# A change to a kernel

A Trainium2 kernel in raw Bass. Each change is traced through the code before it is run; then its result is given, and at the end why.

## The inputs

From the reference program:

~~~python
D_MODEL = 1024
BATCH = 1
SEQ = 1024
DEPTH = 2
CHUNK = 64
Q_BLOCK = 128
HEAD_DIM = 64
EPS = 1e-5
NEG = -1e30
A_HEADS = 4
A_V_DIM = 2 * HEAD_DIM
B_HEADS = 4
B_KV_HEADS = 2
B_GROUP = B_HEADS // B_KV_HEADS
B_WINDOW = 128
B_WIN_CHUNKS = B_WINDOW // CHUNK
C_HEADS = 4
N_ALIBI = A_HEADS + B_HEADS
D_MIX = A_HEADS * A_V_DIM + B_HEADS * HEAD_DIM + C_HEADS * HEAD_DIM
D_FF = 4 * D_MODEL
SPLIT_SIZES = (
    A_HEADS * 2 * HEAD_DIM,
    A_HEADS * 2 * HEAD_DIM,
    A_HEADS * A_V_DIM,
    B_HEADS * HEAD_DIM,
    B_KV_HEADS * HEAD_DIM,
    B_KV_HEADS * HEAD_DIM,
    C_HEADS * HEAD_DIM,
    C_HEADS * HEAD_DIM,
    C_HEADS * HEAD_DIM,
    C_HEADS,
)
D_IN = sum(SPLIT_SIZES)
kernel_name = "hybrid_diff_swa_sink_fox_block"
_drawn_inputs = setup_inputs
def setup_inputs(seed: int = 0) -> dict:
    key = jax.random.key(seed)
    ks = jax.random.split(key, 13)
    nrm = jax.random.normal
    f32 = jnp.float32
    x = nrm(ks[0], (BATCH, SEQ, D_MODEL), f32)
    w_in = nrm(ks[1], (DEPTH, D_MODEL, D_IN), f32) * D_MODEL ** -0.5
    a_lambda = 0.1 * nrm(ks[2], (DEPTH, 4, HEAD_DIM), f32)
    a_subln = 1.0 + 0.02 * nrm(ks[3], (DEPTH, A_V_DIM), f32)
    b_sinks = 0.5 * nrm(ks[4], (DEPTH, B_HEADS), f32)
    c_fbias = 3.0 + 0.5 * nrm(ks[5], (DEPTH, C_HEADS), f32)
    w_out = nrm(ks[6], (DEPTH, D_MIX, D_MODEL), f32) * D_MIX ** -0.5
    g_mix = 1.0 + 0.02 * nrm(ks[7], (DEPTH, D_MODEL), f32)
    g_mlp = 1.0 + 0.02 * nrm(ks[8], (DEPTH, D_MODEL), f32)
    w_up = nrm(ks[9], (DEPTH, D_MODEL, D_FF), f32) * D_MODEL ** -0.5
    w_down = nrm(ks[10], (DEPTH, D_FF, D_MODEL), f32) * D_FF ** -0.5
    g_final = 1.0 + 0.02 * nrm(ks[11], (D_MODEL,), f32)
    return {"x": x, "w_in": w_in, "a_lambda": a_lambda, "a_subln": a_subln, "b_sinks": b_sinks,
            "c_fbias": c_fbias, "w_out": w_out, "g_mix": g_mix, "g_mlp": g_mlp,
            "w_up": w_up, "w_down": w_down, "g_final": g_final}
def setup_inputs(seed=0):
    import zlib
    import numpy as np
    out = dict(_drawn_inputs(seed))
    spreads = {}
    factors = {'a_subln': 4.618, 'b_sinks': 37.517, 'g_final': 23.147, 'c_fbias': 22.976, 'g_mlp': 4.792}
    for name, (base, spread) in spreads.items():
        noise = np.random.default_rng([zlib.crc32(name.encode()), seed]).standard_normal(out[name].shape)
        drawn = base * np.exp(spread * noise) if base else spread * noise
        out[name] = __import__('jax').numpy.asarray(drawn.astype(out[name].dtype))
    for name, factor in factors.items():
        out[name] = (out[name] * factor).astype(out[name].dtype)
    return out
~~~

## The kernel

This version passes the check below. Parts that the changes do not touch are left out, as marked.

~~~python
import math
from contextlib import ExitStack
import numpy as np
import concourse.bass as bass
from concourse import mybir
F32 = mybir.dt.float32
F32R = mybir.dt.float32r
ALU = mybir.AluOpType
ACT = mybir.ActivationFunctionType
AX = mybir.AxisListType
P = 128
BANK = 512
KB = 1024
def hybrid_encoder(nc, x, w_in, a_lambda, a_subln, b_sinks, c_fbias, w_out, g_mix, g_mlp,
                   w_up, w_down, g_final, out):
    _, S, D = x.shape
    DEPTH = w_in.shape[0]
    HD = a_lambda.shape[2]
    AH, BH, CH = 4, b_sinks.shape[1], c_fbias.shape[1]
# ... lines 20 to 23 left out
    NC = D // P
    NQ = S // P
    GROUPS = F // D
    assert (S, D, HD, F) == (1024, 1024, 64, 4096) and NC == 8 and NQ == 8
    PAIRS = 8
    SPLIT = 1 + 3 * (PAIRS - 1) + 1
    NPART = SPLIT - 1
    NOUT = NC
    NSLAB = SPLIT + NOUT + GROUPS * 2 * NC
    OFF_AK = AH * 2 * HD
    OFF_AV = 2 * OFF_AK
    OFF_BQ = OFF_AV + AH * 2 * HD
# ... lines 36 to 52 left out
    CREDIT = 2
    SLOPE_A = [2.0 ** (-8.0 * (2 * h + 1) / (AH + BH)) for h in range(AH)]
    SLOPE_B = [2.0 ** (-8.0 * (2 * h + 2) / (AH + BH)) for h in range(BH)]
# ... lines 56 to 62 left out
    class Run:
        def __init__(self, groups, parity):
# ... lines 65 to 74 left out
            at = 0
# ... lines 76 to 111 left out
    x_rows = x[0].rearrange("(b p) d -> p b d", p=P)
    out_rows = out[0].rearrange("(b p) d -> p b d", p=P)
    x_saved = nc.dram_tensor("x_saved", (P, NC * S), F32, kind="Internal").ap()
    with ExitStack() as ctx:
# ... lines 116 to 118 left out
        def place(name, shape, offset, dtype=F32):
            return nc.alloc_sbuf_tensor_at(name, shape, dtype, offset=base + offset)
        W_AT, H_AT, PART_AT, PROBS_AT, PT_AT = 0, 20 * KB, 84 * KB, 132 * KB, 148 * KB
        TMP_AT, RMS_AT, GATE_AT, X_AT, T_AT = 156 * KB, 160 * KB, 164 * KB, 168 * KB, 200 * KB
        w_raw = place("w_raw", [P, NC, P], W_AT)
        w_hi = place("w_hi", [P, 2, NC, P], W_AT + 4 * KB, F32R)
        w_lo = place("w_lo", [P, 2, NC, P], W_AT + 12 * KB, F32R)
        h_hi = place("h_hi", [P, NC, S], H_AT, F32R)
        h_lo = place("h_lo", [P, NC, S], H_AT + 32 * KB, F32R)
        q_hi = place("q_hi", [P, 2, S], PART_AT, F32R)
        q_lo = place("q_lo", [P, 2, S], PART_AT + 8 * KB, F32R)
        k_hi = place("k_hi", [P, 2, S], PART_AT + 16 * KB, F32R)
        k_lo = place("k_lo", [P, 2, S], PART_AT + 24 * KB, F32R)
        v_parts = place("v_parts", [P, 2, NQ, 2, P], PART_AT + 32 * KB, F32R)
        probs = place("probs", [P, 4, S], PROBS_AT)
        pt_hi = place("pt_hi", [P, NQ, P], PT_AT, F32R)
        pt_lo = place("pt_lo", [P, NQ, P], PT_AT + 4 * KB, F32R)
        mix_hi = place("mix_hi", [P, NC, S], PART_AT, F32R)
        mix_lo = place("mix_lo", [P, NC, S], PART_AT + 32 * KB, F32R)
        u_hi = place("u_hi", [P, NC, S], PART_AT, F32R)
# ... lines 139 to 152 stand in the diff
        def small(name, shape, dtype=F32):
            t = place(name, shape, cursor[0], dtype)
            cursor[0] += (4 * int(np.prod(shape[1:])) + 31) // 32 * 32
            assert base + cursor[0] <= nc.sbuf_usable_end
            return t
        ident = small("ident", [P, P])
        ones = small("ones", [P, 1])
        far = small("far", [P, S])
        near = small("near", [P, 2 * P])
        causal = small("causal", [P, P])
        NPAR = (2 * DEPTH + 1) * NC
        param = small("param", [P, 64])
        mix_gain = small("mix_gain", [P, DEPTH * NC])
        q_scale = small("q_scale", [P, PAIRS])
        slope = small("slope", [P, 16])
        neg_slope = small("neg_slope", [P, 16])
        sink_raw = small("sink_raw", [P, DEPTH * BH])
        sink = small("sink", [P, DEPTH * 4])
        neg_lam = small("neg_lam", [P, DEPTH])
# ... lines 172 to 177 stand in the diff
        sink_exp = small("sink_exp", [P, 8])
        inv_sum = small("inv_sum", [P, 8])
        lam_ratio = small("lam_ratio", [P, 8])
        o_sq = small("o_sq", [P, AH * NQ])
        o_inv = small("o_inv", [P, AH * NQ])
        o_sq_now = small("o_sq_now", [P, 2 * NQ])
        slope_now = small("slope_now", [P, 4])
        wait_slot = small("wait_slot", [P, 1])
        cum_q = small("cum_q", [P, NQ * CH])
        par_raw = place("par_raw", [64, P], TMP_AT)
        ps = [ctx.enter_context(nc.psum_tensor(f"ps{i}", [P, 2 * BANK], F32)) for i in range(4)]
        w_loaded = sem("w_loaded")
        w_hi_done = sem("w_hi_done")
        w_split = sem("w_split")
        slab_done = sem("slab_done")
        evacuated = sem("evacuated")
        x_loaded = [sem(f"x_loaded{i}") for i in range(4)]
        x_turned = sem("x_turned")
        x_ready = sem("x_ready")
        squared = sem("squared")
        sq_added = sem("sq_added")
        h_hi_done = sem("h_hi_done")
        h_split = sem("h_split")
        ss_done = sem("ss_done")
        rms_done = sem("rms_done")
# ... lines 203 to 218 left out
        scores_read = sem("scores_read")
# ... lines 220 to 228 left out
        pt_split = sem("pt_split")
# ... lines 230 to 238 left out
        mix_split = sem("mix_split")
        setup_pool = sem("setup_pool")
        setup_dve = sem("setup_dve")
        setup_act = sem("setup_act")
        setup_pe = sem("setup_pe")
        par_loaded = sem("par_loaded")
        bc_loaded = sem("bc_loaded")
        out_done = sem("out_done")
        block = ctx.enter_context(nc.Block())
        def w_dram(matrix, l):
            return matrix[l].rearrange("(c p) n -> p c n", p=P)
        def slab_no(region, m, j):
            return 2 * m + j + (SPLIT if region else 0)
        def ring_free(region, m, j):
            if region and isinstance(m, int) and m == 0:
                return SPLIT + CREDIT
# ... lines 255 to 264 stand in the diff
                for g in (g_mix, g_mlp):
                    sp.dma_start(par_raw[r:r + NC, :], g[l].rearrange("(c p) -> c p", p=P)).then_inc(par_loaded, 16)
                    r += NC
# ... lines 268 to 277 stand in the diff
                    sp.dma_start(dst, src).then_inc(w_loaded, 16)
# ... lines 279 to 285 stand in the diff
                    if c0 is None:
                        at = OFF_BQ + (HD if s == SPLIT - 1 else 0)
                        parts = [(w_raw[:, :, g * HD:(g + 1) * HD],
                                  win[:, :, at + 2 * HD * g:at + 2 * HD * g + HD]) for g in range(2)]
# ... lines 290 to 297 stand in the diff
                    load_proj(s)
                wo = w_dram(w_out, l).rearrange("p c (m j n) -> m j p c n", j=2, n=P)
                for j in range(2):
                    load(l, SPLIT + j, halves(wo[0, j]))
                half = NC // 2
                for i in range(2):
                    sp.wait_ge(y_turned, NC * l + half * (i + 1))
                    sp.dma_start(xt[:, half * i:half * (i + 1)].rearrange("p c s -> p (c s)"),
                                 x_saved[:, half * S * i:half * S * (i + 1)]).then_inc(x_back[i], 16)
                with sp.Fori(1, NOUT // 2) as m:
                    for j in range(2):
                        load(l, slab_no(1, m, j), halves(wo[m, j]))
# ... lines 310 to 318 left out
            for i in range(4):
                w = D // 4
                sp.wait_ge(rows_done, 2 * (i + 1))
                sp.dma_start(out_rows[:, :, i * w:(i + 1) * w], rows[:, :, i * w:(i + 1) * w]).then_inc(out_done, 16)
            sp.wait_ge(out_done, 4 * 16)
        @block.gpsimd
        def _(pool):
            pool.memset(par_raw[:], 0.0).then_inc(setup_pool, 1)
            pool.memset(ident[:], 0.0).then_inc(setup_pool, 1)
            pool.memset(causal[:], 0.0).then_inc(setup_pool, 1)
            pool.iota(far[:], [[-1, S]], base=S - P, channel_multiplier=1,
                      allow_small_or_imprecise_dtypes=True).then_inc(setup_pool, 1)
            pool.iota(near[:], [[-1, 2 * P]], base=P, channel_multiplier=1,
                      allow_small_or_imprecise_dtypes=True).then_inc(setup_pool, 1)
            pool.wait_ge(setup_pool, 5)
            pool.affine_select(out=ident[:], in_=ident[:], compare_op=ALU.not_equal, fill=1.0, base=0,
                               pattern=[[-1, P]], channel_multiplier=1).then_inc(setup_pool, 1)
            pool.affine_select(out=causal[:], in_=causal[:], compare_op=ALU.is_ge, fill=NEG, base=0,
                               pattern=[[-1, P]], channel_multiplier=1).then_inc(setup_pool, 1)
            def add_squares(n0, c, slot):
                pool.wait_ge(squared, n0 + (c + 1))
                if isinstance(c, int) and c == 0:
                    nc.gpsimd.tensor_tensor(sq_sum[:], ring[slot][:], ones[:, 0:1].to_broadcast([P, S]),
                                            ALU.mult).then_inc(sq_added, 1)
                else:
                    pool.wait_ge(sq_added, n0 + (c + CREDIT))
                    nc.gpsimd.tensor_tensor(sq_sum[:], sq_sum[:], ring[slot][:], ALU.add).then_inc(sq_added, 1)
# ... lines 346 to 354 stand in the diff
                    nc.gpsimd.tensor_tensor(o, o, o_inv[:, n * NQ:(n + 1) * NQ].unsqueeze(2).to_broadcast([P, NQ, P]),
                                            ALU.mult).then_inc(o_scaled, 1)
                norm_squares(2 * NC * l + NC)
                norm_squares(2 * NC * l + 2 * NC)
        @block.scalar
        def _(act):
            def split_w(l, region, m, j):
                act.wait_ge(w_loaded, 32 * NSLAB * l + 32 * slab_no(region, m, j) + 32)
                act.wait_ge(slab_done, NSLAB * l + ring_free(region, m, j))
                nc.scalar.activation(w_hi[:, j], w_raw[:], ACT.Copy).then_inc(w_hi_done, 1)
            def prepare(n0, gain, c, slot):
                act.wait_ge(sq_added, n0 + c + 1)
                nc.scalar.activation(ring[slot][:], xt[:, c], ACT.Square).then_inc(squared, 1)
# ... lines 368 to 386 stand in the diff
                    nc.scalar.activation(w_hi[:, j], w_raw[:], ACT.Copy).then_inc(w_hi_done, 1)
# ... lines 388 to 399 stand in the diff
                g_in, g_tmp = cum[96:P], gate_tmp[96:P]
                bias = param[96:P, bass.ds(l + (NPAR + DEPTH), 1)]
                nc.scalar.activation(g_tmp, g_in, ACT.Abs, bias=bias)
                act.drain()
# ... lines 404 to 409 stand in the diff
                part_high(2, k_hi[:, 0])
                def spread_out(head, n, p):
                    act.wait_ge(cum_ps, 5 * l + n)
                    nc.scalar.activation(o_out[:, B0 + head % 2], ps[p][:], ACT.Copy, scale=-1.0).then_inc(cum_out, 1)
                act.wait_ge(x_spilled, 16 * l + 16)
                spread_out(0, 1, 3)
                act.wait_ge(cum_ps, 5 * l + 2)
                nc.scalar.activation(cum_q[:].rearrange("p (b h) -> p b h", h=CH),
                                     ps[2][:, 0:NQ * 32].rearrange("p (b h) -> p b h", h=32)[:, :, 32 - CH:32],
                                     ACT.Copy).then_inc(cum_out, 1)
                split_proj(5, 1)
                spread_out(1, 3, 2)
                def values_high(pair, slot):
                    act.wait_ge(v_turned, (PAIRS - 1) * l + pair + 1)
                    nc.scalar.activation(v_parts[:, slot, :, 0], ps[1][:].rearrange("p (b d) -> p b d", d=P),
                                         ACT.Copy).then_inc(part_hi, 1)
                values_high(0, 0)
                def forget_bias(t, run, s0):
# ... lines 428 to 433 left out
                    nc.scalar.activation(probs[:, t % 4, 0:i * P], o_out[:, B0 + j, 0:i * P], ACT.Identity,
                                         bias=cum_q[:, i * CH + h:i * CH + h + 1]).then_inc(bias_done, 1)
                def probs_hi(s0, t, b0, blocks, wide):
                    if wide is not None:
                        act.wait_ge(first_turned, WIDE * l + wide + 1)
                        nc.scalar.activation(pt_hi[:, 0:NQ // 2], ps[2][:, 0:BANK].rearrange("p (b q) -> p b q", q=P),
                                             ACT.Copy).then_inc(first_hi, 1)
                        b0, blocks = NQ // 2, blocks - NQ // 2
                    act.wait_ge(turned, s0 + (t + 1 + CREDIT))
                    nc.scalar.activation(pt_hi[:, b0:b0 + blocks],
                                         ps[2][:, b0 * P:(b0 + blocks) * P].rearrange("p (b q) -> p b q", q=P),
                                         ACT.Copy).then_inc(pt_hi_done, 1)
                def store_o(s0, t, pair, grp, i, j, n):
                    act.wait_ge(o_summed, s0 + (t + 1))
                    sums = BANK * (t % 2) + 2 * P
                    if grp == "B":
                        for k in range(2):
                            at = i * P + (pair - B0) * HD
# ... lines 452 to 457 left out
                    at = i * P + (0 if j is None else HD * j)
                    o = ps[3][:, sums:sums + w]
                    inv = inv_sum[:, n % 8:n % 8 + 1]
                    if j is None:
                        nc.scalar.activation(ps[3][:, sums + P:sums + 2 * P], o, ACT.Square, scale=inv,
                                             accum_out=o_sq_now[:, t:t + 1])
                    nc.scalar.activation(o_out[:, pair, at:at + w], o, ACT.Copy, scale=inv).then_inc(o_stored, 1)
                def exponentials(m0, n, width, sl, sink_at=None):
                    act.wait_ge(max_done, m0 + (n + 1))
                    e = nc.scalar.activation(probs[:, n % 4, 0:width], probs[:, n % 4, 0:width], ACT.Exp,
                                             bias=neg_max[:, n % 8:n % 8 + 1], scale=sl,
                                             accum_out=row_sum[:, n % 8:n % 8 + 1])
                    if sink_at is not None:
                        e = nc.scalar.activation(sink_exp[:, n % 8:n % 8 + 1], sink[:, bass.ds(sink_at, 1)], ACT.Exp,
                                                 bias=neg_max[:, n % 8:n % 8 + 1], scale=sl)
                    e.then_inc(exp_done, 1)
                def attend(run, s0, m0, w0, pair0, slab0):
                    if run is RUN_C or run is RUN_CB:
                        forget_bias(0, run, s0)
                    for t in range(run.n + 2):
# ... lines 478 to 482 left out
                        def exp_of(k):
# ... lines 484 to 488 left out
                            else:
                                at = 2 * (pair0 + pp) + k + (j or 0)
# ... lines 491 to 528 left out
                for n, c in enumerate(MIX_CHUNK):
                    act.wait_ge(y_turned, NC * l + n + 1)
                    nc.scalar.activation(mix_hi[:, c], ps[2 + n % 2][:], ACT.Copy,
                                         scale=mix_gain[:, bass.ds(NC * l + c, 1)]).then_inc(mix_hi_done, 1)
                def prepared(n0, gain, m_slab, m, j, n_slab):
                    act.wait_ge(evacuated, NSLAB * l + n_slab + (1 + CREDIT))
# ... lines 535 to 539 left out
                def hidden(g, m, j):
                    act.wait_ge(evacuated, NSLAB * l + slab_no(1, NC * g + m + NC // 2, j) + (1 + CREDIT))
                    nc.scalar.activation(ring[j][:], ring[j][:], ACT.Square)
                    act.drain()
                    nc.scalar.activation(u_hi[:, 2 * m + j], ring[j][:], ACT.Copy).then_inc(relu_sq, 1)
# ... lines 545 to 574 left out
                down(GROUPS - 1, NC // 2 - 1, True)
            for c in range(NC):
                if c == 0:
                    act.wait_ge(evacuated, NSLAB * DEPTH + CREDIT)
                    act.wait_ge(sq_added, 2 * NC * DEPTH + NC)
                    nc.scalar.activation(ring[1][:], xt[:, NC - 1], ACT.Square).then_inc(squared, 1)
                if c == 4:
                    root_mean_square(2 * DEPTH + 1)
                if c >= 2:
                    act.wait_ge(y_turned, NC * DEPTH + c - 1)
                nc.scalar.activation(turn_in[c % 2], xt[:, c], ACT.Copy,
                                     scale=param[:, 2 * DEPTH * NC + c:2 * DEPTH * NC + c + 1]).then_inc(y_ready, 1)
# ... lines 587 to 592 stand in the diff
                for j, s in enumerate((s_lo, s_hi)):
                    V.memset(slope[:, 2 * q + j:2 * q + j + 1], s)
                    V.memset(neg_slope[:, 2 * q + j:2 * q + j + 1], -s)
                    V.memset(q_scale[j * HD:(j + 1) * HD, q:q + 1], HD ** -0.5 / s)
            V.memset(mix_gain[:], 1.0)
            dve.wait_ge(setup_pool, 5)
            for t in (far, near):
                V.scalar_tensor_tensor(out=t[:], in0=t[:], scalar=-1.0, in1=t[:], op0=ALU.mult, op1=ALU.min)
            V.drain()
            for t, w in ((far, S), (near, 2 * P)):
# ... lines 603 to 642 stand in the diff
            def result(l, region, m, j):
                dve.wait_ge(slab_done, NSLAB * l + slab_no(region, m, j) + (1 + CREDIT))
                return ps[j][:]
            def h_low(n0, gain, c):
                dve.wait_ge(h_hi_done, n0 + c + 1)
                V.scalar_tensor_tensor(out=h_lo[:, c], in0=xt[:, c], scalar=param[:, bass.ds(gain, 1)],
                                       in1=h_hi[:, c].bitcast(F32), op0=ALU.mult, op1=ALU.subtract).then_inc(h_split, 1)
            def invert_rms(n):
                dve.wait_ge(rms_done, n)
# ... lines 652 to 661 stand in the diff
                def part_low(s, lo, hi, src):
                    dve.wait_ge(part_hi, NPART * l + s)
                    V.tensor_tensor(lo, src, hi.bitcast(F32), ALU.subtract).then_inc(split_done, 1)
                def evacuate(s, pair, kind, p):
                    dve.wait_ge(slab_done, NSLAB * l + s + (1 + CREDIT))
                    if kind:
                        dve.wait_ge(split_done, NPART * l + (s - 1))
                    if kind == 0:
                        e = V.scalar_tensor_tensor(out=part[:], in0=ps[p][:], scalar=q_scale[:, bass.ds(pair, 1)],
                                                   in1=inv_rms[:], op0=ALU.mult, op1=ALU.mult)
                    else:
                        e = V.tensor_tensor(part[:], ps[p][:], inv_rms[:], ALU.mult)
# ... lines 674 to 682 stand in the diff
                dve.wait_ge(slab_done, NSLAB * l + 1 + CREDIT)
                V.tensor_tensor(cum[96:P], ps[0][96:P], inv_rms[96:P], ALU.mult).then_inc(evacuated, 1)
                dve.wait_ge(gate_log, l + 1)
                g_in, g_tmp = cum[96:P], gate_tmp[96:P]
                V.tensor_scalar(g_in, g_in, param[96:P, bass.ds(l + (NPAR + DEPTH), 1)], 0.0, ALU.add, ALU.min)
                V.drain()
                V.tensor_tensor(g_tmp, g_in, g_tmp, ALU.subtract)
# ... lines 690 to 695 stand in the diff
                evacuate(2, 0, 1, 0)
                split_proj(4, 0)
                part_low(2, k_lo[:, 0], k_hi[:, 0], part[:])
                evacuate(3, 0, 2, 1)
                split_proj(5, 1)
                values_low(3, 0)
                def probs_lo(s0, t, b0, blocks, wide):
                    if wide is not None:
                        dve.wait_ge(first_hi, WIDE * l + wide + 1)
                        V.tensor_tensor(pt_lo[:, 0:NQ // 2], ps[2][:, 0:BANK].rearrange("p (b q) -> p b q", q=P),
                                        pt_hi[:, 0:NQ // 2].bitcast(F32), ALU.subtract).then_inc(first_split, 1)
                        b0, blocks = NQ // 2, blocks - NQ // 2
                    dve.wait_ge(pt_hi_done, s0 + (t + 1))
                    V.tensor_tensor(pt_lo[:, b0:b0 + blocks],
                                    ps[2][:, b0 * P:(b0 + blocks) * P].rearrange("p (b q) -> p b q", q=P),
                                    pt_hi[:, b0:b0 + blocks].bitcast(F32), ALU.subtract).then_inc(pt_split, 1)
                def biased_max(s0, m0, t, back, n, width, bias, sc, sink_at=None, p0=0):
# ... lines 713 to 715 left out
                    at = n % 8
                    V.tensor_tensor_reduce(out=probs[:, n % 4, 0:width], in0=ps[0][:, p0:p0 + width], in1=bias, scale=1.0,
                                           scalar=-3e38, op0=ALU.add, op1=ALU.max, accum_out=row_max[:, at:at + 1])\
                        .then_inc(scores_read, 1)
                    V.drain()
# ... lines 721 to 727 left out
                def combine(m0, n, width):
# ... lines 729 to 731 left out
                    V.drain()
                    V.tensor_scalar(lam_ratio[:, c:c + 1], inv_sum[:, c + 1:c + 2], row_sum[:, c:c + 1],
                                    neg_lam[:, bass.ds(l, 1)], ALU.mult, ALU.mult)
                    V.drain()
                    V.scalar_tensor_tensor(out=probs[:, s, 0:width], in0=probs[:, s + 1, 0:width],
                                           scalar=lam_ratio[:, c:c + 1], in1=probs[:, s, 0:width],
                                           op0=ALU.mult, op1=ALU.add).then_inc(combined, 1)
                def invert_sum(m0, n, maps, with_sink):
                    dve.wait_ge(exp_done, m0 + (n + maps))
                    c = slice(n % 8, n % 8 + maps)
                    if with_sink:
                        V.tensor_tensor(row_sum[:, c], row_sum[:, c], sink_exp[:, c], ALU.add)
                        V.drain()
                    V.reciprocal(inv_sum[:, c], row_sum[:, c]).then_inc(combined, 1)
                def sum_values(s0, t, grp):
                    dve.wait_ge(pv_done, s0 + (t + 1))
                    maps, w = (2 if grp == "B" else 1), (P if grp == "A" else HD)
                    at = BANK * (t % 2)
# ... lines 750 to 752 left out
                def attend(run, s0, m0, w0, pair0, slab0):
                    for t in range(run.n + 2):
# ... lines 755 to 757 left out
                        def max_of(k):
# ... lines 759 to 763 left out
                            elif grp == "B":
                                at = 2 * (pair0 + pp) + k
# ... lines 766 to 853 left out
                def down(g, m, last):
                    for j in range(2):
# ... lines 856 to 858 left out
                        if last and not (isinstance(m, int) and j == 1):
                            dve.wait_ge(h_hi_done, 2 * NC * l + 2 * m + (2 * NC + j + 1))
                            V.scalar_tensor_tensor(out=h_lo[:, 2 * m + j], in0=xt[:, 2 * m + j],
                                                   scalar=param[:, bass.ds(2 * NC * l + 2 * m + (2 * NC + j), 1)],
                                                   in1=h_hi[:, 2 * m + j].bitcast(F32), op0=ALU.mult,
                                                   op1=ALU.subtract).then_inc(h_split, 1)
# ... lines 865 to 879 left out
            V.drain()
            for c in range(NC):
                dve.wait_ge(y_turned, NC * DEPTH + c + 1)
                V.tensor_tensor(rows[:, :, c * P:(c + 1) * P], ps[FINAL_PS[c % 3]][:].rearrange("p (b d) -> p b d", d=P),
                                rms_col[:].unsqueeze(2).to_broadcast([P, NQ, P]), ALU.mult).then_inc(rows_done, 1)
        @block.tensor
        def _(pe):
            def products(region, m, j, l, hi, lo, ready, count, between=None):
                pe.wait_ge(w_split, NSLAB * l + slab_no(region, m, j) + (1 + CREDIT))
                pe.wait_ge(evacuated, NSLAB * l + ring_free(region, m, j))
# ... lines 890 to 900 left out
            def turn(src, dst, count, done):
                for b in range(count):
                    tr = nc.tensor.transpose(dst[:, b * P:(b + 1) * P], src[:, b * P:(b + 1) * P], ident[:])
                tr.then_inc(done, 1)
            def sum_squares(n):
                pe.wait_ge(sq_added, NC * n + (NC + CREDIT))
                for b in range(NQ):
                    mm = nc.tensor.matmul(ps[2][:, b:b + 1], sq_sum[:, b * P:(b + 1) * P], ones[:], start=True, stop=True)
                mm.then_inc(ss_done, 1)
            def spread_rms(n):
                pe.wait_ge(rms_inverted, n)
                for b in range(NQ):
                    mm = nc.tensor.matmul(ps[2][:, b * P:(b + 1) * P], rms_col[:, b:b + 1].to_broadcast([P, P]), ident[:],
                                          start=True, stop=True)
                mm.then_inc(rms_spread, 1)
            pe.sem_inc(slab_done, CREDIT)
# ... lines 917 to 933 stand in the diff
                        for t in range(S // BANK):
                            mm = nc.tensor.matmul(ps[p][:, bass.ts(t, BANK)], w[:, j, c], h[:, c, bass.ts(t, BANK)],
                                                  start=(c == 0 and n == 0), stop=(c == NC - 1 and n == 2))
                    if c == NC - 1:
                        mm.then_inc(slab_done, 1)
                def project(s):
                    pe.wait_ge(w_split, NSLAB * l + s + (1 + CREDIT))
                    pe.wait_ge(evacuated, NSLAB * l + s - 1 + CREDIT)
                    if s:
                        pe.wait_ge(h_split, h_count)
                    for c in range(NC):
                        if s == 1 and c == NC // 2:
                            spread_rms(2 * l + 1)
                        if s == 0:
                            pe.wait_ge(h_split, 2 * NC * l + c + 1)
                        piece(s, s % 2, s % 2, c)
                def spread(head, p):
                    pick = ident[96:P, F_ROW + head:F_ROW + head + 1].to_broadcast([32, P])
                    for t in range(S // BANK):
# ... lines 953 to 961 stand in the diff
                spread(0, 3)
                for b in range(NQ):
                    tr = nc.tensor.transpose(ps[2][:, b * 32:(b + 1) * 32], cum[96:P, b * P:(b + 1) * P],
                                             ident[96:P, 96:P])
                tr.then_inc(cum_ps, 1)
                project(3)
                pe.wait_ge(cum_out, 5 * l + 2)
                spread(1, 2)
                pe.wait_ge(evacuated, NSLAB * l + (4 + CREDIT))
                turn(part, ps[1], NQ, v_turned)
                def scores(m0, n, qs, ks, i, j, k0, width, p0, read):
                    pe.wait_ge(scores_read, m0 + (read + CREDIT))
# ... lines 974 to 981 left out
                def turn_probs(s0, t, slots, b0, blocks, early, ready, count):
                    pe.wait_ge(ready, count)
                    pe.wait_ge(pt_split, s0 + (t + (0 if early else 1)))
                    for k, slot in enumerate(slots):
                        for b in range(blocks):
                            at = (b0 + k * blocks + b) * P
                            tr = nc.tensor.transpose(ps[2][:, at:at + P], probs[:, slot, b * P:(b + 1) * P], ident[:])
                            if blocks > NQ // 2 and b == NQ // 2 - 1:
                                tr.then_inc(first_turned, 1)
                    tr.then_inc(turned, 1)
                def values(s0, t, slot, b0, k0, blocks, cols, wide):
                    if wide is None:
                        pe.wait_ge(pt_split, s0 + (t + 2))
# ... lines 995 to 997 left out
                    at = BANK * (t % 2)
                    for k, (e0, e1) in enumerate(cols):
                        w = e1 - e0
                        o = ps[3][:, at:at + 2 * w]
                        for b in range(blocks):
                            if b == NQ // 2:
                                pe.wait_ge(pt_split, s0 + (t + 2))
# ... lines 1005 to 1155 left out
~~~

## The check

Each version is built for the chip and then run in the instruction-level simulator with its race detector on. The run must end, and the outputs must be finite and agree with the reference within bounds. A version can fail by a data race, a semaphore race, a deadlock, NaN or inf, wrong values, a read of memory that it has not written, or a refusal by the build. The simulator fills memory that was never written with NaN and refuses most reads of bytes that still belong to an earlier tile.

## Change 1, to the kernel above

~~~diff
--- before.py
+++ after.py
@@ -139,14 +139,15 @@
         u_lo = place("u_lo", [P, NC, S], PART_AT + 32 * KB, F32R)
         rows = place("rows", [P, NQ, D], PART_AT)
         ring = [place("ring0", [P, S], PT_AT), place("ring1", [P, S], PT_AT + 4 * KB)]
+        first_sq = place("first_sq", [P, NQ, S], PART_AT + 32 * KB)
         turn_in = [probs[:, 0], probs[:, 1]]
         gate_tmp = place("gate_tmp", [P, S], PT_AT)
         sq_sum = place("sq_sum", [P, S], TMP_AT)
         part = place("part", [P, S], TMP_AT)
         inv_rms = place("inv_rms", [P, S], RMS_AT)
         cum = place("cum", [P, S], GATE_AT)
-        lam_raw = place("lam_raw", [P, DEPTH * 4 * HD], GATE_AT)
-        lam_prod_place = place("lam_prod", [P, DEPTH * 2 * HD], RMS_AT)
+        lam_raw = place("lam_raw", [P, DEPTH * 4 * HD], PT_AT + 4 * KB)
+        lam_prod_place = place("lam_prod", [P, DEPTH * 2 * HD], PT_AT + 6 * KB)
         o_out = place("o_out", [P, PAIRS, S], X_AT)
         xt = place("xt", [P, NC, S], X_AT)
         cursor = [T_AT]
@@ -172,6 +173,7 @@
         lam_dot = small("lam_dot", [P, DEPTH * 2])
         eps = small("eps", [P, 1])
         rms_col = small("rms_col", [P, NQ])
+        row_sq = small("row_sq", [P, NQ])
         row_max = small("row_max", [P, 8])
         neg_max = small("neg_max", [P, 8])
         row_sum = small("row_sum", [P, 8])
@@ -255,10 +257,7 @@
             return slab_no(region, m, j) - 1 + CREDIT
         @block.sync
         def _(sp):
-            def load_x(i):
-                w = D // 4
-                sp.dma_start(rows[:, :, i * w:(i + 1) * w], x_rows[:, :, i * w:(i + 1) * w]).then_inc(x_loaded[i], 16)
-            load_x(0)
+            sp.dma_start(rows[:, :, 0:D // 4], x_rows[:, :, 0:D // 4]).then_inc(x_loaded[0], 16)
             sp.wait_ge(setup_pool, 1)
             r = 0
             for l in range(DEPTH):
@@ -268,10 +267,6 @@
             sp.dma_start(par_raw[r:r + NC, :], g_final.rearrange("(c p) -> c p", p=P)).then_inc(par_loaded, 16)
             sp.dma_start(par_raw[NPAR:NPAR + DEPTH, :], a_subln).then_inc(par_loaded, 16)
             sp.dma_start(par_raw[NPAR + DEPTH:NPAR + 2 * DEPTH, F_ROW:P], c_fbias).then_inc(par_loaded, 16)
-            sp.dma_start(lam_raw[:], a_lambda.rearrange("(o l) k d -> o (l k d)", o=1).to_broadcast([P, DEPTH * 4 * HD])).then_inc(bc_loaded, 16)
-            sp.dma_start(sink_raw[:], b_sinks.rearrange("(o l) h -> o (l h)", o=1).to_broadcast([P, DEPTH * BH])).then_inc(bc_loaded, 16)
-            for i in range(1, 4):
-                load_x(i)
             def load(l, s, parts):
                 sp.wait_ge(w_split, NSLAB * l + s + CREDIT)
                 for dst, src in parts:
@@ -279,7 +274,7 @@
             def halves(src):
                 h = NC // 2
                 return [(w_raw[:, h:NC], src[:, h:NC]), (w_raw[:, 0:h], src[:, 0:h])]
-            with sp.Fori(0, DEPTH) as l:
+            for l in range(DEPTH):
                 win = w_dram(w_in, l)
                 def load_proj(s):
                     c0 = PROJ_COLS[s]
@@ -290,8 +285,11 @@
                     else:
                         parts = halves(win[:, :, c0:c0 + P])
                     load(l, s, parts)
-                for s in range(2):
-                    load_proj(s)
+                load_proj(0)
+                if l == 0:
+                    sp.dma_start(lam_raw[:], a_lambda.rearrange("(o l) k d -> o (l k d)", o=1).to_broadcast([P, DEPTH * 4 * HD])).then_inc(bc_loaded, 16)
+                    sp.dma_start(sink_raw[:], b_sinks.rearrange("(o l) h -> o (l h)", o=1).to_broadcast([P, DEPTH * BH])).then_inc(bc_loaded, 16)
+                load_proj(1)
                 sp.wait_ge(h_split, 2 * NC * l + NC)
                 sp.dma_start(x_saved, xt[:].rearrange("p c s -> p (c s)")).then_inc(x_spilled, 16)
                 for s in range(2, SPLIT):
@@ -346,9 +344,8 @@
             def norm_squares(n0):
                 for c in range(NC):
                     add_squares(n0, c, c % 2)
-            pool.sem_inc(sq_added, CREDIT)
-            norm_squares(0)
-            with pool.Fori(0, DEPTH) as l:
+            pool.sem_inc(sq_added, NC + CREDIT)
+            for l in range(DEPTH):
                 pool.wait_ge(o_inv_done, l + 1)
                 for n in range(AH):
                     o = o_out[:, n].rearrange("p (b e) -> p b e", e=P)
@@ -368,19 +365,33 @@
                 nc.scalar.activation(h_hi[:, c], xt[:, c], ACT.Copy,
                                      scale=param[:, bass.ds(gain, 1)]).then_inc(h_hi_done, 1)
             def root_mean_square(n):
-                act.wait_ge(ss_done, n)
+                act.wait_ge(ss_done, n - 1)
                 nc.scalar.activation(rms_col[:], ps[2][:, 0:NQ], ACT.Sqrt, bias=eps[:, 0:1], scale=1.0 / D)\
                     .then_inc(rms_done, 1)
             def rms_to_rows(n):
                 act.wait_ge(rms_spread, n)
                 nc.scalar.activation(inv_rms[:], ps[2][:], ACT.Copy).then_inc(rms_out, 1)
+            for i in range(1, 4):
+                w = D // 4
+                act.dma_start(rows[:, :, i * w:(i + 1) * w], x_rows[:, :, i * w:(i + 1) * w]).then_inc(x_loaded[i], 16)
             act.sem_inc(o_stored, CREDIT)
-            act.wait_ge(setup_dve, 1)
-            nc.scalar.activation(lam_dot[:], lam_dot[:], ACT.Exp).then_inc(setup_act, 1)
-            for c in range(NC - 1):
+            act.sem_inc(squared, NC)
+            def first_squares(b):
+                if b == 0:
+                    for i in range(4):
+                        act.wait_ge(x_loaded[i], 16)
+                nc.scalar.activation(first_sq[:, b], rows[:, b], ACT.Square, accum_out=row_sq[:, b:b + 1])
+            for c in range(NC):
                 act.wait_ge(x_ready, c + 1)
-                prepare(0, c, c, c % 2)
-            with act.Fori(0, DEPTH) as l:
+                nc.scalar.activation(h_hi[:, c], xt[:, c], ACT.Copy, scale=param[:, c:c + 1]).then_inc(h_hi_done, 1)
+                if c in (0, 3):
+                    act.wait_ge(w_loaded, 64 if c else 32)
+                    nc.scalar.activation(w_hi[:, c // 3], w_raw[:], ACT.Copy).then_inc(w_hi_done, 1)
+                if c >= NC // 2:
+                    for b in range(2):
+                        first_squares(2 * (c - NC // 2) + b)
+            act.drain()
+            for l in range(DEPTH):
                 def split_proj(s, j):
                     act.wait_ge(w_loaded, 32 * NSLAB * l + 32 * s + 32)
                     act.wait_ge(slab_done, NSLAB * l + s - 1 + CREDIT)
@@ -388,12 +399,15 @@
                 def part_high(s, dst):
                     act.wait_ge(evacuated, NSLAB * l + s + (1 + CREDIT))
                     nc.scalar.activation(dst, part[:], ACT.Copy).then_inc(part_hi, 1)
-                split_proj(0, 0)
-                act.wait_ge(x_ready, NC)
-                act.wait_ge(evacuated, NSLAB * l + CREDIT)
-                prepare(2 * NC * l, 2 * NC * l + NC - 1, NC - 1, 1)
-                split_proj(1, 1)
-                root_mean_square(2 * l + 1)
+                if l:
+                    split_proj(0, 0)
+                    act.wait_ge(evacuated, NSLAB * l + CREDIT)
+                    prepare(2 * NC * l, 2 * NC * l + NC - 1, NC - 1, 1)
+                    split_proj(1, 1)
+                    root_mean_square(2 * l + 1)
+                else:
+                    nc.scalar.activation(rms_col[:], row_sq[:], ACT.Sqrt, bias=eps[:, 0:1], scale=1.0 / D)\
+                        .then_inc(rms_done, 1)
                 split_proj(2, 0)
                 rms_to_rows(2 * l + 1)
                 act.wait_ge(evacuated, NSLAB * l + (1 + CREDIT))
@@ -404,6 +418,9 @@
                 nc.scalar.activation(g_tmp, g_tmp, ACT.Exp, scale=-1.0)
                 act.drain()
                 nc.scalar.activation(g_tmp, g_tmp, ACT.Ln, bias=1.0).then_inc(gate_log, 1)
+                if l == 0:
+                    act.wait_ge(setup_dve, 1)
+                    nc.scalar.activation(lam_dot[:], lam_dot[:], ACT.Exp).then_inc(setup_act, 1)
                 split_proj(3, 1)
                 part_high(1, q_hi[:, 0])
                 split_proj(4, 0)
@@ -587,6 +604,11 @@
         @block.vector
         def _(dve):
             V = nc.vector
+            dve.sem_inc(w_split, CREDIT)
+            dve.sem_inc(evacuated, CREDIT)
+            dve.sem_inc(scores_read, CREDIT)
+            dve.sem_inc(pt_split, 1)
+            dve.sem_inc(mix_split, CREDIT)
             V.memset(ones[:], 1.0)
             V.memset(eps[:], EPS)
             for q, (s_lo, s_hi) in enumerate(SLOPES):
@@ -603,40 +625,9 @@
                 V.memset(t[0:CHUNK, w - CHUNK:w], NEG)
             V.memset(near[:, 0:CHUNK], NEG)
             V.memset(near[CHUNK:P, CHUNK:P], NEG)
-            dve.wait_ge(bc_loaded, 32)
-            lam4 = lam_raw[:].rearrange("p (a k d) -> p a k d", k=2, d=HD)
-            lam_prod = lam_prod_place[:].rearrange("p (a d) -> p a d", d=HD)
-            V.tensor_tensor(lam_prod, lam4[:, :, 0], lam4[:, :, 1], ALU.mult)
+            dve.wait_ge(setup_pe, 1)
+            V.tensor_copy(param[:], ps[1][:, 0:64])
             V.drain()
-            V.tensor_reduce(lam_dot[:], lam_prod, AX.X, ALU.add).then_inc(setup_dve, 1)
-            for l in range(DEPTH):
-                for p in range(2):
-                    for j in range(2):
-                        at = 4 * l + 2 * p + j
-                        h = 2 * j + p
-                        V.tensor_scalar(sink[:, at:at + 1], sink_raw[:, l * BH + h:l * BH + h + 1], 1.0 / SLOPE_B[h],
-                                        None, ALU.mult)
-            dve.wait_ge(setup_act, 1)
-            for l in range(DEPTH):
-                lam_init = 0.8 - 0.6 * math.exp(-0.3 * l)
-                V.tensor_tensor(neg_lam[:, l:l + 1], lam_dot[:, 2 * l + 1:2 * l + 2], lam_dot[:, 2 * l:2 * l + 1],
-                                ALU.subtract)
-                V.drain()
-                V.tensor_scalar(neg_lam[:, l:l + 1], neg_lam[:, l:l + 1], -lam_init, None, ALU.add)
-            dve.wait_ge(setup_pe, 1)
-            V.tensor_copy(param[:], ps[3][:, 0:64])
-            V.drain()
-            for l in range(DEPTH):
-                lam_init = 0.8 - 0.6 * math.exp(-0.3 * l)
-                for c in range(AH):
-                    V.tensor_scalar(mix_gain[:, l * NC + c:l * NC + c + 1], param[:, NPAR + l:NPAR + l + 1],
-                                    1.0 - lam_init, None, ALU.mult)
-            V.drain()
-            dve.sem_inc(w_split, CREDIT)
-            dve.sem_inc(evacuated, CREDIT)
-            dve.sem_inc(scores_read, CREDIT)
-            dve.sem_inc(pt_split, 1)
-            dve.sem_inc(mix_split, CREDIT)
             def split_w(l, region, m, j):
                 dve.wait_ge(w_hi_done, NSLAB * l + slab_no(region, m, j) + 1)
                 V.tensor_tensor(w_lo[:, j], w_raw[:], w_hi[:, j].bitcast(F32), ALU.subtract).then_inc(w_split, 1)
@@ -652,10 +643,14 @@
                 V.reciprocal(rms_col[:], rms_col[:]).then_inc(rms_inverted, 1)
             for c in range(NC):
                 dve.wait_ge(x_turned, c + 1)
-                V.tensor_copy(xt[:, c], ps[c % 2][:]).then_inc(x_ready, 1)
+                V.tensor_copy(xt[:, c], ps[2 + c % 2][:]).then_inc(x_ready, 1)
                 if c:
                     h_low(0, c - 1, c - 1)
-            with dve.Fori(0, DEPTH) as l:
+                if c in (1, 4):
+                    dve.wait_ge(w_hi_done, 1 + c // 4)
+                    V.tensor_tensor(w_lo[:, c // 4], w_raw[:], w_hi[:, c // 4].bitcast(F32), ALU.subtract).then_inc(w_split, 1)
+            h_low(0, NC - 1, NC - 1)
+            for l in range(DEPTH):
                 def split_proj(s, j):
                     dve.wait_ge(w_hi_done, NSLAB * l + s + 1)
                     V.tensor_tensor(w_lo[:, j], w_raw[:], w_hi[:, j].bitcast(F32), ALU.subtract).then_inc(w_split, 1)
@@ -674,9 +669,10 @@
                     e.then_inc(evacuated, 1)
                 def values_low(s, slot):
                     part_low(s, v_parts[:, slot, :, 1], v_parts[:, slot, :, 0], ps[1][:].rearrange("p (b d) -> p b d", d=P))
-                split_proj(0, 0)
-                h_low(2 * NC * l, 2 * NC * l + NC - 1, NC - 1)
-                split_proj(1, 1)
+                if l:
+                    split_proj(0, 0)
+                    h_low(2 * NC * l, 2 * NC * l + NC - 1, NC - 1)
+                    split_proj(1, 1)
                 invert_rms(2 * l + 1)
                 split_proj(2, 0)
                 dve.wait_ge(rms_out, 2 * l + 1)
@@ -690,6 +686,35 @@
                 V.drain()
                 V.tensor_tensor_scan(g_in, ones[96:P, 0:1].to_broadcast([32, S]), g_tmp, 0.0, ALU.mult, ALU.add)\
                     .then_inc(cum_ready, 1)
+                if l == 0:
+                    dve.wait_ge(setup_pool, 7)
+                    dve.wait_ge(bc_loaded, 32)
+                    lam4 = lam_raw[:].rearrange("p (a k d) -> p a k d", k=2, d=HD)
+                    lam_prod = lam_prod_place[:].rearrange("p (a d) -> p a d", d=HD)
+                    V.tensor_tensor(lam_prod, lam4[:, :, 0], lam4[:, :, 1], ALU.mult)
+                    V.drain()
+                    V.tensor_reduce(lam_dot[:], lam_prod, AX.X, ALU.add).then_inc(setup_dve, 1)
+                    for n in range(DEPTH):
+                        for p in range(2):
+                            for j in range(2):
+                                at = 4 * n + 2 * p + j
+                                h = 2 * j + p
+                                V.tensor_scalar(sink[:, at:at + 1], sink_raw[:, n * BH + h:n * BH + h + 1], 1.0 / SLOPE_B[h],
+                                                None, ALU.mult)
+                    dve.wait_ge(setup_act, 1)
+                    for n in range(DEPTH):
+                        lam_init = 0.8 - 0.6 * math.exp(-0.3 * n)
+                        V.tensor_tensor(neg_lam[:, n:n + 1], lam_dot[:, 2 * n + 1:2 * n + 2], lam_dot[:, 2 * n:2 * n + 1],
+                                        ALU.subtract)
+                        V.drain()
+                        V.tensor_scalar(neg_lam[:, n:n + 1], neg_lam[:, n:n + 1], -lam_init, None, ALU.add)
+                    V.drain()
+                    for n in range(DEPTH):
+                        lam_init = 0.8 - 0.6 * math.exp(-0.3 * n)
+                        for c in range(AH):
+                            V.tensor_scalar(mix_gain[:, n * NC + c:n * NC + c + 1], param[:, NPAR + n:NPAR + n + 1],
+                                            1.0 - lam_init, None, ALU.mult)
+                    V.drain()
                 evacuate(1, 0, 0, 1)
                 split_proj(3, 1)
                 part_low(1, q_lo[:, 0], q_hi[:, 0], part[:])
@@ -917,17 +942,16 @@
             pe.sem_inc(turned, CREDIT)
             pe.wait_ge(setup_pool, 6)
             pe.wait_ge(par_loaded, 16 * (2 * DEPTH + 3))
-            nc.tensor.transpose(ps[3][:, 0:64], par_raw[:], ident[0:64, 0:64]).then_inc(setup_pe, 1)
-            for c in range(NC):
+            nc.tensor.transpose(ps[1][:, 0:64], par_raw[:], ident[0:64, 0:64]).then_inc(setup_pe, 1)
+            def turn_x(c):
                 if c % 2 == 0:
                     pe.wait_ge(x_loaded[c // 2], 16)
                 if c >= 2:
                     pe.wait_ge(x_ready, c - 1)
                 for b in range(NQ):
-                    tr = nc.tensor.transpose(ps[c % 2][:, b * P:(b + 1) * P], rows[:, b, c * P:(c + 1) * P], ident[:])
+                    tr = nc.tensor.transpose(ps[2 + c % 2][:, b * P:(b + 1) * P], rows[:, b, c * P:(c + 1) * P], ident[:])
                 tr.then_inc(x_turned, 1)
-            pe.wait_ge(x_ready, NC)
-            with pe.Fori(0, DEPTH) as l:
+            for l in range(DEPTH):
                 h_count = 2 * NC * l + NC
                 def piece(s, j, p, c):
                     for n, (w, h) in enumerate(((w_hi, h_hi), (w_hi, h_lo), (w_lo, h_hi))):
@@ -953,9 +977,27 @@
                         mm = nc.tensor.matmul(ps[p][:, bass.ts(t, BANK)], pick, cum[96:P, bass.ts(t, BANK)],
                                               start=True, stop=True)
                     mm.then_inc(cum_ps, 1)
-                project(0)
-                sum_squares(2 * l)
-                project(1)
+                if l == 0:
+                    turn_x(0)
+                    turn_x(1)
+                    for c in range(NC + 3):
+                        if c + 2 < NC:
+                            turn_x(c + 2)
+                        if c < NC:
+                            pe.wait_ge(h_split, c + 1)
+                            if c == 0:
+                                pe.wait_ge(w_split, 1 + CREDIT)
+                            piece(0, 0, 0, c)
+                        if c == NC + 1:
+                            spread_rms(1)
+                        if c >= 3:
+                            if c == 3:
+                                pe.wait_ge(w_split, 2 + CREDIT)
+                            piece(1, 1, 1, c - 3)
+                else:
+                    project(0)
+                    sum_squares(2 * l)
+                    project(1)
                 project(2)
                 pe.wait_ge(cum_ready, l + 1)
                 pe.wait_ge(rms_out, 2 * l + 1)
~~~

### Trace

1. The diff, in order.
- Placement: new `first_sq` at PART_AT + 32 KB. `lam_raw` and `lam_prod` move to PT_AT + 4 KB and + 6 KB. New `row_sq` [P, 8].
- Sync: only the first quarter of `rows` loads here. The a_lambda and b_sinks loads follow `load_proj(0)`. `l` becomes a Python loop.
- Pool: `sq_added` starts at NC + CREDIT, and `norm_squares(0)` goes.
- Scalar: `root_mean_square` waits for `n - 1`. Three x loads are issued here, `squared` gets NC, the first norm uses `first_squares`, splits 0 and 1 move into the x loop, and the lambda Exp follows the gate Ln.
- Vector: credits move to the top. `param` comes from ps[1] and x from ps[2]/ps[3]. Splits 0 and 1 move into the x loop, and the lambda, sink and gain work follows the scan.
- Tensor: x turns interleave with slabs 0 and 1, and `sum_squares(0)` goes.

2. Placement. PART_AT is 84 KB, so `rows` is 84 to 116 and `first_sq` is 116 to 148, over `v_parts` and `probs`, ending at PT_AT. `gate_tmp` is 148 to 152. `lam_raw` holds 2*4*64*4 = 2 KB at 152 to 154, and `lam_prod` holds 1 KB at 154 to 155. Does `gate_tmp`, live just before the lambda work, meet `lam_raw`? It ends at 152, so no. The next users of 152 KB are `pt_lo` (vector, after its own drains) and `ring[1]`, much later. The small growth is 32 bytes.

3. Does anything else touch `first_sq` while it is written? In layer 0 `v_parts` is written by scalar after `act.drain()`, and by vector after `part_hi`. `probs` comes after many scalar increments that follow the drain. `rows` is read by scalar up to block 7 and by tensor. The first writer over it is `part_high(1, q_hi[:, 0])`, after `evacuated` 4, which needs slab 1, issued after all turns. The accesses are ordered.

4. x turns. `turn_x(0)` writes ps[2] and `turn_x(1)` writes ps[3]. `turn_x(2)` waits `x_ready` 1, meaning vector has copied ps[2]. `turn_x(5)` waits 4, so chunk 3 has left ps[3]. `turn_x(7)` waits 6, so chunk 5 has left ps[3]. Banks 0 and 1 of the first two tensors hold nothing but slabs and the parameter transpose. Vector copies ps[1] to `param` before any `x_ready`, and slab 1 starts only after `w_split` 4, so that read is finished.

5. Weights and a possible cycle. `w_split` starts at 2. Sync loads slab 0, `w_loaded` 32. Scalar at c = 0 splits it, `w_hi_done` 1. Vector at c = 1 waits for 1 and raises `w_split` to 3. Sync waits 1 + 2 = 3 and loads slab 1, `w_loaded` 64. Scalar at c = 3 splits it, and vector at c = 4 raises `w_split` to 4. Could vector at c = 4 be starved by tensor? It needs `x_turned` 5, from `turn_x(4)` in tensor's c = 2 trip. Before it, tensor's c = 1 trip needs `h_split` 2, given by vector at c = 2 after `turn_x(2)`, already issued in trip 0. At trip 3 tensor needs `h_split` 4, which vector gives at c = 4 just before `w_split` 4. Nothing circles.

6. The tail. Trip 7 waits `h_split` 8, from `h_low(0, 7)` after the loop. That call waits `h_hi_done` 8, which follows scalar's read of xt[7] after `x_ready` 8, so the just-written xt[7] is visible through a semaphore chain. Trip 9 runs `spread_rms(1)` into ps[2]. Its last x tenant, chunk 6, was copied before `x_ready` 7, hence before `h_split` 8. It waits `rms_inverted` 1, which needs `rms_done` 1. Scalar issues that Sqrt after its eight chunks, without waiting for any slab. Then `piece(1, 1, 1, 7)` at trip 10 ends slab 1. `slab_done` is 2 + 2 = 4, as before.

7. Slab accumulation. Slab 0 accumulates in ps[0] and slab 1 in ps[1], while transposes and the spread write ps[2] and ps[3]. The Trainium skill says `first_mm` clears only the written bank's bits, so open groups in other banks keep their state. `start` falls at c = 0 of each slab, in order.

8. First norm value. `row_sq[p, b]` sums x² of token b*128 + p over 1024 features. The removed matmul gave the same token at `ps[2][m, b]`. `first_squares` waits for all four `x_loaded`. Trips c = 4 to 7 make blocks 0 to 7: c = 4 gives 0 and 1, c = 7 gives 6 and 7. `act.drain()` stands before the Sqrt reads the accumulators. The scale 1/D and `eps` agree.

9. Counts. `ss_done` now reaches 1 after `sum_squares(1)`, and norm 2 waits for 1. Norm 3 waits 2, and the final norm 5 waits 4. `squared` starts at 8, and pool's first MLP add waits 9. `sq_added` starts at 10: scalar chunk 0 waits 9, chunk 1 waits 10, chunk 2 waits 11, so two ring slots as before. `sum_squares(1)` waits 18 = 10 + 8. `h_hi_done` and `h_split` each reach 8, `w_hi_done` 2. The increments agree.

10. Lambda work. Vector after the scan waits `bc_loaded` 32, reduces, and gives `setup_dve`. Scalar, after giving `gate_log`, waits for it and gives `setup_act`. Vector had already taken `gate_log`. Sync issued both loads after slab 0 without needing anything later. `neg_lam` is drained before its second update, and `mix_gain` reads the drained `param`. Scalar first uses `sink` and `mix_gain` after later vector increments. No cycle, and each value is written before use.

11. Removed orderings. Pool's early adds used to imply that its setup was finished, `causal` included. The new `dve.wait_ge(setup_pool, 7)` stands before vector's `evacuate(1)`, so consumers downstream inherit it. `ones`, read by pool, was memset before `x_ready`, which precedes scalar's later `squared`. Tensor's lost `wait_ge(x_ready, NC)` is replaced by `h_split` 8 for every use of ps[2] and ps[3].

12. Spill and later slabs. Sync waits `h_split` 8 before `x_saved`, so `xt` is complete. Split 2 overwrites `w_hi[:, 0]` after `slab_done` 3, meaning slab 0 finished. Slabs do not complete out of order, since slab 0 ends at trip 7 and slab 1 at trip 10. Scalar may issue plain DMAs (the Trainium skill places HWDGE on SP and ACT). The left-out attention and MLP lines keep their counts. Python integers for `l` give the same expressions.

13. Weighing. No place leads to a failure. The riskiest new access is `spread_rms(1)` writing ps[2] while slab 1 is open and x chunks have just passed through that tensor. It is closed by `pe.wait_ge(h_split, c + 1)` at c = 7. What remains is a small risk in left-out lines. The forecast is a pass.

Verdict before the run: it passes the check (chance of passing: 85 in 100).

### Result

The version passed the check. It also gave the right result on a Trainium2 chip.

## Why change 1 passed

A near version failed with a data race:

~~~text
RaceCondition: Single-core race (core 0)
READ(h_hi_52) without proper synchronization with prior op WRITE(first_sq_69) which is Activation instruction #11, but this READ is only synchronized with Activation instructions through #9.
Prior Instruction I-706 : ACT Activation wait:S[x_loaded3]>=16 out=[dt.float32@first_sq_69_set:[[8192, 128], [1, 1024]], dt.float32@row_sq_95_set:[[8, 128], [1, 1]]] in=[dt.float32@rows_66_set:[[8192, 128], [1, 1024]], 0, 1, 0] func=ActivationFunctionType.Square 
[cut]
~~~

From that version to this one:

~~~diff
--- before.py
+++ after.py
@@ -140,5 +140,5 @@
         rows = place("rows", [P, NQ, D], PART_AT)
         ring = [place("ring0", [P, S], PT_AT), place("ring1", [P, S], PT_AT + 4 * KB)]
-        first_sq = place("first_sq", [P, NQ, S], W_AT + 20 * KB)
+        first_sq = place("first_sq", [P, NQ, S], PART_AT + 32 * KB)
         turn_in = [probs[:, 0], probs[:, 1]]
         gate_tmp = place("gate_tmp", [P, S], PT_AT)
@@ -147,6 +147,6 @@
         inv_rms = place("inv_rms", [P, S], RMS_AT)
         cum = place("cum", [P, S], GATE_AT)
-        lam_raw = place("lam_raw", [P, DEPTH * 4 * HD], PROBS_AT + 8 * KB)
-        lam_prod_place = place("lam_prod", [P, DEPTH * 2 * HD], PROBS_AT + 12 * KB)
+        lam_raw = place("lam_raw", [P, DEPTH * 4 * HD], PT_AT + 4 * KB)
+        lam_prod_place = place("lam_prod", [P, DEPTH * 2 * HD], PT_AT + 6 * KB)
         o_out = place("o_out", [P, PAIRS, S], X_AT)
         xt = place("xt", [P, NC, S], X_AT)
@@ -688,4 +688,5 @@
                     .then_inc(cum_ready, 1)
                 if l == 0:
+                    dve.wait_ge(setup_pool, 7)
                     dve.wait_ge(bc_loaded, 32)
                     lam4 = lam_raw[:].rearrange("p (a k d) -> p a k d", k=2, d=HD)
~~~

The easiest place to break is the scratch output of `first_squares`: 32 KB that scalar writes in trips c = 4 to 7, while tensor is still multiplying slabs 0 and 1 from `h_hi`. Here `first_sq = place("first_sq", [P, NQ, S], PART_AT + 32 * KB)` covers 116 to 148 KB, the places of `v_parts` and `probs`. Neither is in use yet. `values_high(0, 0)`, the first scalar write there, comes after `act.drain()`.

The near version used `W_AT + 20 * KB`, which is `H_AT`. `first_sq` then covered 20 to 52 KB, exactly `h_hi`. Its message names that pair: a READ of `h_hi` against the WRITE of `first_sq` by Activation #11, with the read synchronized only through #9. The printed wait on `x_loaded3` makes #11 likely `first_squares(0)`, over chunk 0. Scalar's order makes #9 likely the second `w_hi` copy, which `w_split` 4 covers, so the read is likely in `piece(1, 1, 1, 0)`. Nothing makes the square wait for that matmul, and squares could replace its operand. The rule of ordered overlapping accesses comes from the check and the message.

`lam_raw` had to leave `PROBS_AT + 8 * KB`, 140 KB, because the new `first_sq` covers it. At 152 KB it lies clear of `first_sq` and `gate_tmp`.

The trace in hindsight. The forecast was right. Steps 2 and 3 decided it: they place `first_sq` at 116 to 148 KB and ask who else touches it. They do not say that `h_hi` at 20 to 52 KB is the live buffer to avoid. Step 13 ranks `spread_rms(1)` first, while the near run broke on the scratch placement. One clause is false as written: step 3 calls slab 1 "issued after all turns", but its first piece is issued in trip 3, before `turn_x(6)` and `turn_x(7)` in trips 4 and 5. Only its last pieces follow all turns, and the last one raises `slab_done` to 4, so the ordering that step 3 needs still holds. The recounted values hold: `slab_done` 4, `w_split` 4, `sq_added` 18, final norm waiting `ss_done` 4. The uses of `probs`, `sink` and `mix_gain` in attention and the MLP rested partly on left-out lines; the simulator pass settles these for the check, and the separate chip run gave the right result.

To carry over. When a change adds a throwaway output buffer at a fixed SBUF offset, work out its byte range and compare it with every buffer still read by another engine while the scratch is written, including DMA targets such as `lam_raw` that land in the same period.
